# A change to a kernel

A Trainium2 kernel in Tile. Each change is traced through the code before it is run; then its result is given, and at the end why.

## The inputs

From the reference program:

~~~python
D_MODEL = 1024
BATCH = 1
SEQ = 512
DEPTH = 1
HEAD_DIM = 128
HEADS_PER_GROUP = 4
ATTN_GROUPS = ((128, 1), (512, 4), (2048, 16))
N_ATTN_GROUPS = len(ATTN_GROUPS)
ATTN_HEADS = HEADS_PER_GROUP * N_ATTN_GROUPS
ATTN_QK_WIDTH = ATTN_HEADS * HEAD_DIM
ATTN_OUT_WIDTH = HEADS_PER_GROUP * HEAD_DIM
BLOCK = 128
ROPE_THETA = 500000.0
ROPE_DIM = HEAD_DIM // 4
SSM_WIDTH = 512
SSM_GROUP = 16
SSM_GROUPS = SSM_WIDTH // SSM_GROUP
SSM_STATE = 64
DT_MIN = 0.001
DT_MAX = 0.1
D_FF = -(-8 * D_MODEL // (3 * 256)) * 256
PLE_DIM = 256
EPS = 1e-6
IN_WIDTH = 3 * ATTN_QK_WIDTH + SSM_WIDTH + 2 * D_MODEL
kernel_name = "hybrid_dilated_attn_s5_gated_block"
~~~

The reference program's inputs, by name, type and shape:

~~~text
x: float32 [1, 512, 1024]
p: float32 [1, 1, 512, 256]
positions: int32 [1, 512]
g_mix: float32 [1, 1024]
w_in: float32 [1, 1024, 7168]
a_re: float32 [1, 32, 64]
a_im: float32 [1, 32, 64]
log_dt: float32 [1, 32]
b_re: float32 [1, 32, 64, 16]
b_im: float32 [1, 32, 64, 16]
c_re: float32 [1, 32, 16, 64]
c_im: float32 [1, 32, 16, 64]
d_skip: float32 [1, 32, 16]
w_attn_proj: float32 [1, 512, 1024]
w_glu_a: float32 [1, 512, 1024]
w_glu_b: float32 [1, 512, 1024]
w_out: float32 [1, 1024, 1024]
g_ffn: float32 [1, 1024]
w_ffn_gate: float32 [1, 1024, 2816]
w_ffn_up: float32 [1, 1024, 2816]
w_ffn_down: float32 [1, 2816, 1024]
w_ple_gate: float32 [1, 1024, 1024]
w_ple_proj: float32 [1, 256, 1024]
g_final: float32 [1024]
~~~

## The kernel

This version passes the check below. Parts that the changes do not touch are left out, as marked.

~~~python
import math
from contextlib import ExitStack
import numpy as np
import concourse.bass as bass
import concourse.tile as tile
from concourse import mybir
from concourse._compat import with_exitstack
F32 = mybir.dt.float32
F32R = mybir.dt.float32r
I32 = mybir.dt.int32
AF = mybir.ActivationFunctionType
ALU = mybir.AluOpType
AX = mybir.AxisListType
P = 128
T = 512
D = 1024
KD = D // P
NH = 4
NG = 3
HD = 128
QKW = 1536
SSMW = 512
DFF = 2816
PLE = 256
EPS = 1e-6
NEG = -1.0e30
O_U = 3 * QKW
O_GA = O_U + SSMW
O_GS = O_GA + D
SCALE = 1.0 / math.sqrt(HD)
MAGIC = 12582912.0
SLOT = 1024
NG_EARLY = 5
SLACK = 0.8
KINDS = ("scale", "front", "rotary", "first heads", "ssm", "last heads")
C_ID, C_MC, C_MP, C_M1, C_M2, C_E, C_INV, C_SGN, C_N = 0, 128, 256, 384, 512, 640, 656, 657, 658
def make_consts():
# ... lines 38 to 46 left out
    c[:32, C_E:C_E + 16] = np.tile(np.eye(16), (2, 1))
    inv = (500000.0 ** (-np.arange(16) * 2.0 / 32.0)).astype(np.float32)
    c[:, C_INV] = np.tile(inv, 8)
    c[:, C_SGN] = np.tile(np.repeat([-1.0, 1.0], 16), 4)
    return c
def _two_pi_parts():
    rest = 2.0 * math.pi
    parts = []
    for bits in (10, 23):
        q = math.floor(rest * 2.0**bits) / 2.0**bits
        parts.append(q)
        rest -= q
    parts.append(float(np.float32(rest)))
    return parts
TWO_PI = _two_pi_parts()
# ... lines 62 to 67 left out
):
    nc = tc.nc
    ctx.enter_context(tc.manual_schedule())
    pe_now = [0.0]
    ahead_now = [0.0]
    def now():
        return max(pe_now[0], ahead_now[0])
    ready = {}
    def tile_name(ap):
        return getattr(ap, "tensor", ap).name
    def extent(ap):
        t = getattr(ap, "tensor", ap)
        if t is ap or tile_name(ap).startswith(("us", "ks", "ys", "rot", "in_", "out_")):
            return (0, P, 0, 1 << 30)
        pitch = math.prod(t.shape[1:])
        p0, c0 = divmod(ap.offset, pitch)
        return (p0, p0 + ap.ap[0][1], c0, c0 + 1 + sum(abs(s) * (n - 1) for s, n in list(ap.ap)[1:]))
    def mark(ap, at):
        e = extent(ap)
        kept = [r for r in ready.get(tile_name(ap), ())
                if not (e[0] <= r[0][0] and r[0][1] <= e[1] and e[2] <= r[0][2] and r[0][3] <= e[3])]
        ready[tile_name(ap)] = kept + [(e, at)]
    def when(*aps):
        last = 0.0
        for a in aps:
            if hasattr(a, "free_size") and tile_name(a) in ready:
                e = extent(a)
                for r, at in ready[tile_name(a)]:
                    if at > last and r[0] < e[1] and e[0] < r[1] and r[2] < e[3] and e[2] < r[3]:
                        last = at
        return last
    def after(*aps, extra=SLACK):
        return max(0.0, when(*aps) - now() + extra)
    last_read = {}
    def in_psum(ap):
        return tile_name(ap).startswith(("mm", "aux"))
    class Engine:
        def __init__(self, eng, fixed, per, per1):
            self.eng, self.fixed, self.per, self.per1 = eng, fixed, per, per1
            self.free, self.last, self.func = 0.0, 0.0, None
        def __getattr__(self, name):
# ... lines 109 to 111 left out
            def call(dst, *args, **kw):
                per = self.per1 if name in ("tensor_scalar", "tensor_copy", "memset") else self.per
                ins = [a for a in (*args, *kw.values()) if hasattr(a, "free_size")]
                start = max(self.free, pe_now[0], when(*ins),
                            *(last_read.get(tile_name(a), 0.0) for a in ins if in_psum(a)))
                if name == "activation" and args[1] not in (AF.Copy, AF.Square, self.func):
                    self.func = args[1]
                    start += 1.3
                shared = self is pool or self is dve and sum(not in_psum(a) for a in ins) > 1
                cost = self.fixed + per * max(dst.free_size(), ins[0].free_size() if "reduce" in name else 0)
                if shared:
                    other = dve if self is pool else pool
                    if other.free > start:
                        start += 0.4 * other.last
                        if self is dve:
                            other.free += cost
                self.free, self.last = start + cost, cost
                mark(dst, self.free + 0.15)
                for a in ins:
                    if in_psum(a):
                        last_read[tile_name(a)] = self.free + 0.15
                return fn(dst, *args, **kw)
            return call
        def lag(self, extra=0.0):
            return max(0.0, self.free - now() + extra)
    dma_free = [0.0]
    def load(dst, src, eng=nc.sync):
        start = max(dma_free[0], pe_now[0], when(src))
        dma_free[0] = start + max(0.5, src.nbytes() / 3.6e5)
        scattered = tile_name(src).startswith(("us", "ks"))
        mark(dst, dma_free[0] + (6.0 if scattered else 2.0))
        eng.dma_start(dst, src)
    dve = Engine(nc.vector, 0.13, 0.00107, 0.0006)
    pool = Engine(nc.gpsimd, 0.2, 0.0023, 0.0023)
    sca = Engine(nc.scalar, 0.17, 0.00088, 0.00088)
    x, p, w_in = x[0], p[0, 0], w_in[0]
    w_attn_proj, w_glu_a, w_glu_b, w_out = w_attn_proj[0], w_glu_a[0], w_glu_b[0], w_out[0]
    w_ffn_gate, w_ffn_up, w_ffn_down = w_ffn_gate[0], w_ffn_up[0], w_ffn_down[0]
    w_ple_gate, w_ple_proj = w_ple_gate[0], w_ple_proj[0]
    out = out[0]
    x_r = x.rearrange("(i r) d -> r i d", r=4)
    p_r = p.rearrange("(i r) d -> r i d", r=4)
    out_r = out.rearrange("(i r) d -> r i d", r=4)
    cpool = ctx.enter_context(tc.tile_pool(name="cpool", bufs=1))
    wpool = ctx.enter_context(tc.tile_pool(name="wpool", bufs=1))
    psum = ctx.enter_context(tc.tile_pool(name="psum", bufs=1, space=bass.MemoryType.PSUM))
    dram = ctx.enter_context(tc.tile_pool(name="dram", bufs=1, space=bass.MemoryType.DRAM))
    apool = ctx.enter_context(tc.tile_pool(name="apool", bufs=1))
    uid = [0]
    def nm(s):
        uid[0] += 1
        return f"{s}_{uid[0]}"
    banks = {"mm": [], "aux": []}
    bank_free = {}
    def bank(tag):
        name = nm(tag)
        used = banks[tag]
        if len(used) >= 4:
            bank_free[name] = last_read.get(used[-4], 0.0)
        used.append(name)
        return psum.tile([P, 512], F32, tag=tag, name=name, bufs=4)
    def mm_ps():
        return bank("mm")
    def aux_ps():
        return bank("aux")
    def room(n=1):
        used = banks["aux"]
        return max([0.0] + [last_read.get(u, 0.0) - now() for u in used[-4:][:n]])
    chunks = []
    keys = []
    RAW_BUFS, HL_BUFS = 4, 3
    class Weights:
        def __init__(self):
            self.raw = {}
            self.hl = {}
            self.nd = 0
            self.ns = 0
            self.np = 0
        def dma(self):
            i = self.nd
            if i >= len(chunks):
                return
            self.nd += 1
            _, nk, n = chunks[i].shape
            t = wpool.tile([P, SLOT], F32, tag="raw", name=nm("raw"), bufs=RAW_BUFS)
            v = t[:, :nk * n].rearrange("p (k n) -> p k n", n=n)
            load(v, chunks[i])
            self.raw[i] = t
        def split(self):
# ... lines 201 to 209 left out
            hi = wp.tile([P, SLOT], F32R, tag="whi", name=nm("whi"), bufs=4 if end else HL_BUFS)
            lo = wp.tile([P, SLOT], F32R, tag="wlo", name=nm("wlo"), bufs=4 if end else HL_BUFS)
            sca.copy(hi[:, :sz], t[:, :sz])
            def low():
                dve.tensor_sub(lo[:, :sz], t[:, :sz], hi[:, :sz].bitcast(F32))
                while self.nd < min(i + 1 + RAW_BUFS, len(chunks)):
                    self.dma()
            defer(dve, low, hi)
            self.hl[i] = tuple(w[:, :sz].rearrange("p (k n) -> p k n", n=n) for w in (hi, lo))
        def get(self, key, more=1):
            i = self.np
            self.np += 1
            assert keys[i] == key, (keys[i], key)
            self.ahead(more)
            wh, wl = self.hl.pop(i)
            if tile_name(wl) not in ready:
                flush(True)
            return wh, wl
        def ahead(self, n):
            while self.ns < min(self.np + n, len(chunks)):
                self.split()
    ws = Weights()
    def wsrc(w, r0, nk, c0, n):
        return w[r0:r0 + nk * P, c0:c0 + n].rearrange("(k p) n -> p k n", p=P)
    def add(key, w, r0, nk, c0, n):
        keys.append(key)
        chunks.append(wsrc(w, r0, nk, c0, n))
    def add_qk(h):
        for g in range(NG):
            for o in (0, QKW, 2 * QKW)[:2 if g else 3]:
                add("qk", w_in, 0, KD, o + (g * NH + h) * HD, HD)
    def add_v(hp, g):
        for k in range(2):
            add("v", w_in, k * 512, 4, 2 * QKW + g * 512 + hp * 256, 256)
    gate_order = [(key, 2 * mp + j) for mp in range(4) for key in ("ga", "gs") for j in range(2)]
    PLAN = (("v", 0, 1), ("u", 0), ("u", 1), ("u", 2), ("u", 3), ("v2",),
# ... lines 246 to 265 left out
    HF = DFF // 2
    NF = HF // P
# ... lines 268 to 281 left out
    held = []
    def defer(eng, fn, *aps):
        held.append((eng, aps, fn))
    def flush(force=False):
        for item in list(held):
            eng, aps, fn = item
            if force or when(*aps) <= max(now(), eng.free):
                held.remove(item)
                fn()
    bg = []
    def spawn(gen, kind, delay=0.0):
        bg.append([now() + delay, gen, kind])
        bg.sort(key=lambda item: KINDS.index(item[2]))
    def tick(limit=3.0, kinds=KINDS, keys=()):
        flush()
        for item in [item for item in bg if item[2] in kinds]:
            while item[0] <= now() and dve.lag() < limit and sca.lag() < limit:
                if keys and done.issuperset(keys):
                    return
                try:
                    item[0] = next(item[1]) + now()
                except StopIteration:
                    bg.remove(item)
                    break
    done = set()
    def drain(*keys, kinds=KINDS):
        while bg and not (keys and done.issuperset(keys)):
            ahead_now[0] = max(now() + 0.05, min(i[0] for i in bg if i[2] in kinds))
            tick(1e9, kinds, keys)
        ahead_now[0] = 0.0
    def pe_step(ps, cost, *aps):
        pe_now[0] = max(pe_now[0], when(*aps), bank_free.get(tile_name(ps), 0.0)) + cost
        mark(ps, pe_now[0] + 0.13)
    def mmf(ps, lhsT, rhs, start=True, stop=True):
        pe_step(ps, max(0.0017 * rhs.free_size() + 0.01, 0.22), lhsT, rhs)
        nc.tensor.matmul(ps, lhsT=lhsT, rhs=rhs, start=start, stop=stop)
    def transpose(ps, src, n=P):
        pe_step(ps, 0.07, src)
        nc.tensor.transpose(ps, src, ident[:n, :n])
    def mm3(ps, lh, ll, rh, rl, start, stop):
        pe_step(ps, 3 * (0.0135 + 0.000417 * rh.free_size()), lh, ll, rh, rl)
        nc.tensor.matmul(ps, lhsT=lh, rhs=rh, start=start, stop=False)
        nc.tensor.matmul(ps, lhsT=lh, rhs=rl, start=False, stop=False)
        nc.tensor.matmul(ps, lhsT=ll, rhs=rh, start=False, stop=stop)
    def gemm(ps, w, c0, act, start=True, stop=True, k0=0):
        wh, wl = w
        ah, al = act
        nk = wh.shape[1]
        for k in range(nk):
            mm3(ps, wh[:, k, c0:c0 + P], wl[:, k, c0:c0 + P], ah[:, k0 + k, :], al[:, k0 + k, :],
                start and k == 0, stop and k == nk - 1)
            if k == 3:
                ws.ahead(2)
            if k < nk - 1:
                tick()
    cpool.tile([P, 136], F32, name="pad")
    cst = cpool.tile([P, C_N], F32, name="cst")
    ident = cst[:, C_ID:C_ID + P]
    ones = cpool.tile([P, 1], F32, name="ones")
    pool.memset(ones, 1.0)
    halfpi = cpool.tile([P, 1], F32, name="halfpi")
    pool.memset(halfpi, math.pi / 2)
    gmix = cpool.tile([P, KD], F32, name="gmix")
    gffn = cpool.tile([P, KD], F32, name="gffn")
    cosT = cpool.tile([P, T], F32, name="cosT")
    sinT = cpool.tile([P, T], F32, name="sinT")
    warm = psum.tile([P, 512], F32, tag="mm", name="warm", bufs=4)
    rs_res = cpool.tile([P, 4], F32, name="rs_res")
    dve.memset(cosT[:, 0:P], 1.0)
    def keep_warm(n):
        for i in range(n):
            nc.tensor.matmul(warm[:, 0:P], lhsT=cosT[:, 0:P], rhs=cosT[:, 0:P], start=True, stop=True)
    keep_warm(5)
    st = cpool.tile([P, 3, 4], F32, name="xstat")
    st_i = cpool.tile([P, 4], I32, name="xstat_i")
    xn = apool.tile([P, 2, KD, T], F32R, tag="A", name="xn")
    xn_hi, xn_lo = xn[:, 0], xn[:, 1]
    def rsqrt(r, v, t, it, eng=dve):
        dve.tensor_scalar(it, v.bitcast(I32), 1, None, op0=ALU.logical_shift_right)
        dve.tensor_scalar(r.bitcast(I32), it, -1.0, 1597463007.0, op0=ALU.mult, op1=ALU.add)
        for _ in range(3):
            if eng is dve and v.shape[1] == 1:
                eng.scalar_tensor_tensor(t, r, v, r, op0=ALU.mult, op1=ALU.mult)
            else:
                eng.tensor_mul(t, r, r)
                eng.tensor_mul(t, t, v)
            eng.tensor_scalar(t, t, -0.5, 1.5, op0=ALU.mult, op1=ALU.add)
            eng.tensor_mul(r, r, t)
    def blocks(ap):
        return ap.rearrange("p (r b i) -> p b r i", r=4, b=4)
    def inner(ap):
        return ap.rearrange("p (b r i) -> p b r i", r=4, b=4)
    def chunked(ap):
        return ap.rearrange("p (r k a) -> p a r k", r=4, a=2)
    mix = ExitStack()
    L3a = mix.enter_context(tc.tile_pool(name="L3a", bufs=1))
    attnF = L3a.tile([P, NH, T], F32, name="attnF")
    yF = L3a.tile([P, 4, T], F32, name="yF")
    def gate_tile():
        return L3a.tile([P, T], F32, tag="gate", name=nm("gate"), bufs=NG_EARLY)
    ssm = ExitStack()
    SP = ssm.enter_context(tc.tile_pool(name="SP", bufs=1, side="right"))
# ... lines 384 to 389 left out
    din = sb_[0:16, 386:418]
    def reduce_angle(eng, ang, t, n, nh, r):
        eng.tensor_scalar(t, ang, 1.0 / (2 * math.pi), MAGIC, op0=ALU.mult, op1=ALU.add)
        eng.tensor_scalar(n, t, -MAGIC, None, op0=ALU.add)
# ... lines 394 to 398 left out
        for c in TWO_PI:
            for m in (nh, n):
                if eng is pool:
                    eng.tensor_scalar(t, m, -c, None, op0=ALU.mult)
                    eng.tensor_add(r, src, t)
                else:
                    eng.scalar_tensor_tensor(r, m, -c, src, op0=ALU.mult, op1=ALU.add)
                src = r
            yield 0.0
        if eng is pool:
            yield after(r, extra=0.0)
        dve.tensor_scalar(r, r, math.pi, -math.pi, op0=ALU.min, op1=ALU.max)
    rot = dram.tile([2, 16, T], F32, name="rot")
    us = dram.tile([SSMW, 8, 64], F32, name="us")
    kscr = [dram.tile([16, 2, 4, 240], F32, name=f"ks{i}") for i in range(4)]
    yscr = [dram.tile([P, 8, 64], F32, name=f"ys{i}") for i in range(4)]
    u2 = SP.tile([P, 32, 64], F32, name="u2")
    pw = SP.tile([P, 2, 16, 9], F32, name="pw")
    ph = SP.tile([P, 2, 16, 64], F32, name="ph")
    rho = SP.tile([P, 16], F32, name="rho")
    Bb = SP.tile([P, 2, 16, 16], F32, name="Bb")
    bblk = SP.tile([P, 2, 4, 2, 16], F32, name="bblk")
    CT = SP.tile([P, 2, 16, 16], F32, name="CT")
    dT = SP.tile([32, 16], F32, name="dT")
    Hp = SP.tile([P, 2, 4, 2, 64], F32, name="Hp")
    kp = SP.tile([32, 4, P], F32, name="kp")
    pos_i = SP.tile([P, 64], F32, tag="BpT", name="pos").bitcast(I32)
    def sp(shape, tag, bufs=1):
        return SP.tile(shape, F32, tag=tag, name=nm(tag), bufs=bufs)
    def sb(shape, tag, bufs=1):
        return L3b.tile(shape, F32, tag=tag, name=nm(tag), bufs=bufs)
    def rescale():
        for k in range(KD + 2):
            if k < KD:
                dve.tensor_mul(xs[k], xs[k], rs_bc)
            if 1 <= k <= KD:
                sca.copy(xn_hi[:, k - 1], xs[k - 1])
            if k > 1:
                dve.tensor_sub(xn_lo[:, k - 2], xs[k - 2], xn_hi[:, k - 2].bitcast(F32))
            yield 0.0
        done.add("scale")
    def rotary_tables():
        G, V = pool, dve
        w = sp([P, 8, 64], "turn")
        ang, at, an, anh, ar = (w[:, i] for i in range(5))
        G.tensor_copy(ang, pos_i)
        G.tensor_scalar(ang, ang, cst[:, C_INV:C_INV + 1], None, op0=ALU.mult)
        yield from reduce_angle(G, ang, at, an, anh, ar)
        yield after(w, extra=0.0)
        sca.activation(w[:, 7], ar, AF.Sin)
        V.scalar_tensor_tensor(at, ar, -1.0, ar, op0=ALU.mult, op1=ALU.max)
        sca.activation(w[:, 6], at, AF.Sin, scale=-1.0, bias=halfpi)
        for i in range(2):
            load(rot[i].rearrange("f (b c) -> b f c", b=8), w[:, 6 + i])
        wide = sp([P, 2, T], "Bp", 2)
        for i in range(2):
            load(wide[:, i], bass.AP(tensor=rot.tensor, offset=rot.offset + 16 * T * i,
                                     ap=[[0, 8], [T, 16], [1, T]]))
        yield after(wide, extra=0.0)
        c, s = (wide[:, i].rearrange("p (i r) -> p r i", r=4) for i in range(2))
        sca.copy(cosT.rearrange("p (r i) -> p r i", r=4), c)
        sca.activation(sinT.rearrange("p (r i) -> p r i", r=4), s, AF.Copy, scale=cst[:, C_SGN:C_SGN + 1])
        done.add("tables")
    def ssm_prep():
        sc = sp([P, 4, 9, 16], "tb").rearrange("p a b c -> p (a b c)")
# ... lines 464 to 474 left out
        ps = aux_ps()
# ... lines 476 to 479 left out
        def new():
            nxt[0] += 1
            return par[:, nxt[0] - 1, :]
# ... lines 483 to 494 left out
        V = dve
# ... lines 496 to 519 left out
        G = pool
# ... lines 521 to 535 left out
        sn, cs = new(), new()
        sca.activation(sn, rr, AF.Sin, scale=0.5)
        V.scalar_tensor_tensor(t, rr, -1.0, rr, op0=ALU.mult, op1=ALU.max)
        sca.activation(cs, t, AF.Sin, scale=-0.5, bias=halfpi)
# ... lines 540 to 605 left out
    def phases():
        G = pool
# ... lines 608 to 631 left out
    def ssm_inputs(q):
        V = dve
# ... lines 634 to 640 left out
        def tmp():
            return sp([P, 4, 9, 16], "tb")[:, :, 0:8]
# ... lines 643 to 674 left out
    def ssm_outputs(q):
        V = dve
# ... lines 677 to 698 left out
        ps = aux_ps()
# ... lines 700 to 709 left out
        for g2 in range(2):
            load(kscr[q][:, g2, :, 112:240], kp[16 * g2:16 * g2 + 16], nc.scalar)
        if q:
            while ("y", q - 1) not in done:
                yield 0.5
        toep = sp([P, 2, 4, P], "Bp", 2)
        front[q][2] = toep
        yield after(kscr[q], extra=0.0)
        k = kscr[q][:, :, :, :]
        load(toep.rearrange("p a g n -> p (a g) n"),
             bass.AP(tensor=k.tensor, offset=k.offset, ap=[[16, 8], [8 * 240, 16], [240, 8], [1, P]]), nc.scalar)
    def ssm_states(q):
        V = dve
        gs = slice(4 * q, 4 * q + 4)
        w = front[q][0]
        pr, pi = ph[:, 0, gs], ph[:, 1, gs]
        d = sp([P, 2, 4, 64], "turn")
        def tmp():
            return sp([P, 4, 9, 16], "tb").rearrange("p a b c -> p (a b c)")[:, 0:256].rearrange("p (g k) -> p g k", g=4)
        tt = tmp()
        V.tensor_mul(d[:, 0], w[:, 0], pr)
        V.tensor_mul(tt, w[:, 1], pi)
        V.tensor_add(d[:, 0], d[:, 0], tt)
        V.tensor_mul(d[:, 1], w[:, 1], pr)
        V.tensor_mul(tt, w[:, 0], pi)
        V.tensor_sub(d[:, 1], d[:, 1], tt)
        yield 0.0
        for i in range(2):
            for g in range(4):
                V.tensor_tensor_scan(w[:, i, g], rho[:, 4 * q + g:4 * q + g + 1].to_broadcast([P, 64]),
                                     d[:, i, g], 0.0, ALU.mult, ALU.add)
        yield 0.0
        n = slice(0, 63)
        tt = tmp()
        for i, (sa, sb2, op) in enumerate(((0, 1, ALU.subtract), (1, 0, ALU.add))):
            V.tensor_mul(d[:, i], w[:, sa], pr)
            V.tensor_mul(tt, w[:, sb2], pi)
            for g2 in range(2):
                sl = slice(64 * g2, 64 * g2 + 64)
                V.tensor_tensor(Hp[sl, i, :, g2, 1:64], d[sl, i, :, n], tt[sl, :, n], op=op)
        done.add(("states", q))
        yield 0.0
    def ssm_y(q):
        yield after(Hp, front[q][2])
        _, Cp, toep = front[q]
        ps = aux_ps()
        for g in range(4):
            o = ps[:, g * P:(g + 1) * P]
            for i in range(2):
                mmf(o, Cp[:, i, g, 1:9, :].rearrange("p d c -> p (d c)"),
                    Hp[:, i, g].rearrange("p a k -> p (a k)"), i == 0, False)
            for g2 in range(2):
                mmf(o[:, g2 * 64:g2 * 64 + 64], toep[:, g2, g], u2[:, 8 * q + 2 * g + g2, :],
                    False, g2 == 1)
        done.add(("y", q))
        y2 = sp([P, 8, 64], "w", 2)
        sca.activation(y2, ps.rearrange("p (g k) -> p g k", k=64), AF.Gelu_apprx_tanh)
        load(yscr[q], y2, nc.scalar)
    def ssm_store(q):
        yield after(yscr[q], extra=0.0)
        for g in range(8):
            load(yF[16 * g:16 * g + 16, q, :].rearrange("c (s k) -> c s k", s=8),
                 yscr[q].rearrange("(s c) g k -> g c s k", c=16)[g], nc.scalar)
    def together(*gens):
        live = [[now(), g] for g in gens]
        while live:
            for item in list(live):
                if item[0] <= now():
                    try:
                        item[0] = now() + next(item[1])
                    except StopIteration:
                        live.remove(item)
                    yield 0.0
            if live:
                yield max(0.0, min(i[0] for i in live) - now())
    def one_by_one(*gens):
        for gen in gens:
            yield from gen
    def ssm_front():
        yield from ssm_prep()
        done.add("prep")
        yield from phases()
        done.add("phases")
    def ssm_main():
        while "prep" not in done or "u" not in done:
            yield 1.0
        yield from together(ssm_inputs(0), ssm_outputs(0))
        while "phases" not in done:
            yield 1.0
        for q in range(4):
            steps = [one_by_one(ssm_states(q), ssm_y(q), ssm_store(q))]
            if q < 3:
                steps += [ssm_inputs(q + 1), ssm_outputs(q + 1)]
            yield from together(*steps)
        done.add("ssm")
# ... lines 805 to 807 left out
    def attention(h):
        V = dve
# ... lines 810 to 819 left out
        ps = aux_ps()
# ... lines 821 to 840 left out
        yield after(q0, q1, q2, extra=0.0)
# ... lines 842 to 851 left out
        done.add(("scores", h))
        def later(ap):
            return blocks(ap)[:, 1:4]
        prev_r = prev.rearrange("p (b r i) -> p b r i", r=4, b=3)
        def comb(E, dst, op):
            E.tensor_tensor(dst, g1, g2, op=op)
            E.tensor_tensor(dst, dst, cur, op=op)
            E.tensor_tensor(later(dst), later(dst), prev_r, op=op)
# ... lines 860 to 862 left out
        ps = aux_ps()
# ... lines 864 to 873 left out
        yield after(st, extra=0.0)
# ... lines 875 to 877 left out
        yield after(st, extra=0.0)
        sca.activation(st[:, 896:1920], st[:, 896:1920], AF.Exp, scale=SCALE)
        dn = sb([P, T], "mx")
        comb(V, dn, ALU.add)
        while (h // 2, 1) not in vt or 2 not in vt:
            yield 1.0
        v1, v2 = attnF[:, h].rearrange("p (r d) -> p r d", r=4), vt[2]
        yield after(st, v0, v1, v2)
        o = aux_ps()
        for r in range(4):
            sl = slice(r * P, (r + 1) * P)
            mmf(o[:, sl], v1[:, r], g1[:, sl], r == 0, False)
            mmf(o[:, sl], v2[:, r, h * P:(h + 1) * P], g2[:, sl], False, False)
        for b in range(4):
            mmf(blocks(o)[:, b], v0[:, b], blocks(cur)[:, b], False, False)
            if b:
                mmf(blocks(o)[:, b], v0[:, b - 1], prev[:, (b - 1) * P:b * P], False, b == 3)
        sca.copy(attnF[:, h], o)
        yield after(dn, extra=-0.5)
        ps = aux_ps()
        for r in range(4):
            transpose(ps[:, r * P:(r + 1) * P], dn[:, r * P:(r + 1) * P])
        V.reduce_sum(mq, ps.rearrange("p (b c) -> p b c", c=P), axis=AX.X)
        V.reciprocal(mq, mq)
        yield after(mq)
        dps = aux_ps()
        for r in range(4):
            transpose(dps[:, r * P:(r + 1) * P], mq[:, r:r + 1].to_broadcast([P, P]))
        V.tensor_mul(attnF[:, h], attnF[:, h], dps)
        done.add(("attention", h))
    swap16 = [(i + 16) % 32 for i in range(32)]
    def rotate(key, dest, view):
        n = 32 * len(dest)
        while "tables" not in done:
            yield 0.3
        yield after(*(t for t, _ in dest), extra=0.0)
        pk = sb([P, T], "pk")[0:n]
        for j, (t, i) in enumerate(dest):
            sca.copy(pk[32 * j:32 * j + 32], t[0:32, i])
        yield after(pk, extra=0.0)
        sh = sb([P, T], "rsh")[0:n]
        dve.stream_shuffle(sh, pk, swap16)
        if view:
            dve.tensor_mul(inner(pk), inner(pk), blocks(cosT[0:n]))
            dve.tensor_mul(inner(sh), inner(sh), blocks(sinT[0:n]))
        else:
            dve.tensor_mul(pk, pk, cosT[0:n])
            dve.tensor_mul(sh, sh, sinT[0:n])
        dve.tensor_add(pk, pk, sh)
        yield after(pk, extra=0.0)
        for j, (t, i) in enumerate(dest):
            sca.copy(t[0:32, i], pk[32 * j:32 * j + 32])
        done.add(key)
    def do_qk(h):
        dest = []
        for g in range(NG):
            if h and g:
                drain(("scores", h - 1), kinds=("rotary", "first heads", "last heads"))
            t = sb([P, 2, T], "qk", 4)
            for i in range(2 if g else 3):
                ps = mm_ps()
                gemm(ps, get("qk"), 0, (xn_hi, xn_lo))
                out = vT[h] if i == 2 else t[:, i]
                if g == 0:
                    sca.copy(inner(out), blocks(ps))
                else:
                    sca.copy(out, ps)
                if i < 2:
                    dest.append((t, i))
                if (g, i) in ((0, 1), (2, 1)):
                    spawn(rotate(("rot", h, g), dest, g == 0), "rotary")
                    dest = []
                if (g, i) == (0, 1):
                    if h:
                        drain(("values", h - 1), kinds=("rotary", "first heads", "last heads"))
                    vT[h] = sb([P, T], "vT")
                tick()
            qk[h, g] = t
    def v_evac(hp, pv, b):
        sca.copy(attnF[:, 2 * hp:2 * hp + 2, b * P:(b + 2) * P].rearrange("p h (b d) -> p b h d", b=2),
                 pv.rearrange("p (b h d) -> p b h d", b=2, h=2))
    def do_v(hp, g):
        pv = [mm_ps(), mm_ps()]
# ... lines 961 to 978 left out
        pv = [mm_ps() for _ in range(4)]
# ... lines 980 to 995 left out
    L3v = mid.enter_context(tc.tile_pool(name="L3v", bufs=1))
    vt2 = L3v.tile([P, 4, 512], F32, name="vt2")
    xus = ExitStack()
    XU = xus.enter_context(tc.tile_pool(name="XU", bufs=1))
    xu = XU.tile([P, 2, KD, T], F32R, name="xu")
    xu_hi, xu_lo = xu[:, 0], xu[:, 1]
# ... lines 1002 to 1016 left out
    nc.sync.dma_start(pos_i, bass.AP(tensor=ps_.tensor, offset=ps_.offset, ap=[[64, 8], [0, 16], [1, 64]]))
# ... lines 1018 to 1028 left out
    tp, tm, nt = {}, {}, [0]
    def turn(r, hb):
        ps = aux_ps()
        for kk in range(4):
            k = hb * 4 + kk
            transpose(ps[:, kk * P:(kk + 1) * P], xts[r][:, k * P:(k + 1) * P])
        tp[r, hb] = ps.rearrange("p (k t) -> p k t", t=P)
    def half(r, hb):
        return slice(None), slice(hb * 4, hb * 4 + 4), slice(r * P, (r + 1) * P)
    def scaled(r, hb):
        g = gmix[:, hb * 4:hb * 4 + 4].unsqueeze(2).to_broadcast([P, 4, P])
        tm[r, hb] = vt2[:, nt[0] % 3].rearrange("p (k t) -> p k t", t=P)
        nt[0] += 1
        dve.tensor_tensor(tm[r, hb], tp[r, hb], g, op=ALU.mult)
    due = {}
    def high(r, hb):
        sca.copy(xu_hi[half(r, hb)], tm[r, hb])
        due[r, hb, 0] = due[r, hb, 1] = sca.free + 0.15
    def low(r, hb):
        dve.tensor_sub(xu_lo[half(r, hb)], tm[r, hb], xu_hi[half(r, hb)].bitcast(F32))
        due[r, hb, 2] = dve.free + 0.15
    def square(r):
        sca.activation(xts[r], xts[r], AF.Square, accum_out=st[:, 0, r:r + 1])
    wv0 = []
    def product(r, kh, part):
        first = r % 2 == 0 and kh == 0 and part == 0
        if first:
            pv0.append(mm_ps())
        o = pv0[r // 2][:, (r % 2) * 256:(r % 2) * 256 + 256]
        sl = slice(r * P, (r + 1) * P)
        a, w = ((xu_hi, 0), (xu_hi, 1), (xu_lo, 0))[part]
        for k in range(4 * kh, 4 * kh + 4):
            pe_now[0] = max(pe_now[0], due[r, kh, part])
            pe_step(o, 0.12, wv0[kh][w])
            nc.tensor.matmul(o, lhsT=a[:, k, sl], rhs=wv0[kh][w][:, k % 4],
                             start=first and k == 0,
                             stop=r % 2 == 1 and kh == 1 and part == 2 and k == KD - 1)
    def weights(n):
        ws.ahead(n)
    ps = mm_ps()
    transpose(ps[:, 0:KD], grow, KD)
    dve.tensor_copy(gmix, ps[:, 0:KD])
    keep_warm(5)
    turn(0, 0)
    turn(0, 1)
    scaled(0, 0)
    scaled(0, 1)
    high(0, 0)
    wv0.append(get("v", 0))
    high(0, 1)
    keep_warm(6)
    low(0, 0)
    flush(True)
    low(0, 1)
    product(0, 0, 0)
    ws.ahead(1)
    turn(1, 0)
    turn(1, 1)
    scaled(1, 0)
    scaled(1, 1)
# ... lines 1089 to 1094 left out
    low(1, 0)
    wv0.append(get("v", 0))
    low(1, 1)
    product(0, 1, 0)
# ... lines 1099 to 1111 left out
    product(1, 1, 2)
    turn(3, 0)
    turn(3, 1)
    scaled(3, 0)
    high(3, 0)
# ... lines 1117 to 1124 left out
    for r in (2, 3):
        for part in range(3):
            product(r, 0, part)
        if r == 2:
            for part in range(3):
                product(r, 1, part)
        else:
            product(3, 1, 0)
            product(3, 1, 1)
    square(2)
    square(3)
    dve.tensor_scalar(st[:, 1], st[:, 0], 1.0 / D, EPS, op0=ALU.mult, op1=ALU.add)
    rsqrt(rs_res, st[:, 1], st[:, 2], st_i)
    product(3, 1, 2)
    xs = [t[:, i] for t, i in ((yF, 0), (yF, 1), (yF, 2), (yF, 3), (vt2, 3), (vt2, 0), (attnF, 2), (attnF, 3))]
    for k in range(KD):
        pool.tensor_add(xs[k], xu_hi[:, k].bitcast(F32), xu_lo[:, k].bitcast(F32))
    spawn(ssm_main(), "ssm")
    spawn(ssm_front(), "front")
    spawn(rotary_tables(), "rotary")
    pu = [mm_ps(), mm_ps()]
    gemm(pu[0], get("u"), 0, (xu_hi, xu_lo))
    ps = aux_ps()
    for r in range(4):
        transpose(ps[:, r * P:(r + 1) * P], rs_res[:, r:r + 1].to_broadcast([P, P]))
    rs_bc = sp([P, 2, 4, 9, 16], "Cp", 2).rearrange("p i g d c -> p (i g d c)")[:, 0:T]
    sca.copy(rs_bc, ps)
    spawn(rescale(), "scale")
    for b in range(4):
        sca.activation(attnF[:, 0:2, b * P:(b + 1) * P],
                       pv0[b // 2][:, (b % 2) * 256:(b % 2) * 256 + 256].rearrange("p (h d) -> p h d", h=2),
                       AF.Copy, scale=rs_res[:, b:b + 1])
    vt[0, 1] = True
    gemm(pu[1], get("u"), 0, (xu_hi, xu_lo))
    def do_u(m):
        if m < 2:
            ps = pu[m]
        else:
            ps = mm_ps()
            gemm(ps, get("u"), 0, (xu_hi, xu_lo))
        usb = sp([P, 8, 64], "w", 2)
        dve.tensor_mul(usb.rearrange("p (a r) k -> p a r k", a=2), chunked(ps), chunked(rs_bc))
        load(us[m * P:(m + 1) * P], usb)
        if m == 3:
            done.add("u")
        tick()
    gate_t = {}
    late = []
    def do_gates(a, b):
        for key, m in gate_order[a:b]:
            ps = mm_ps()
            gemm(ps, get(key), 0, (xn_hi, xn_lo))
            t = late[0]() if late else gate_tile()
            sca.activation(t, ps, AF.Sigmoid)
            gate_t[key, m] = t
            tick()
    def split_act(src, dst):
        for k in range(4):
            yield after(src[:, k], extra=0.0)
            sca.copy(dst[:, 0, k], src[:, k])
            yield after(dst[:, 0, k], extra=0.0)
            dve.tensor_sub(dst[:, 1, k], src[:, k], dst[:, 0, k].bitcast(F32))
    for step in PLAN[1:]:
# ... lines 1188 to 1191 left out
        elif step[0] == "v2":
            do_v2()
            xus.close()
            L3b = mid.enter_context(tc.tile_pool(name="L3b", bufs=1))
# ... lines 1196 to 1200 left out
        else:
            if step[1] == 3:
                drain("prep")
            if step[1] == NG_EARLY:
# ... lines 1205 to 1207 left out
                R = again.enter_context(tc.tile_pool(name="R", bufs=1, side="right"))
                xr = R.tile([P, 4, D], F32, name="xr")
                load(xr, x_r.rearrange("r i d -> i r d"))
                mg = ExitStack()
                GL = mg.enter_context(tc.tile_pool(name="GL", bufs=1, side="right"))
                late.append(lambda: GL.tile([P, T], F32, tag="gate", name=nm("gate"), bufs=16 - NG_EARLY))
                yt = GL.tile([P, 2, 4, T], F32R, name="yt")
                GL.tile([P, 120], F32, name="pad_gl")
                spawn(split_act(yF, yt), "rotary")
            if step[2] == 16:
                drain()
                mid.close()
                M = mg.enter_context(tc.tile_pool(name="M", bufs=1))
                at = M.tile([P, 2, 4, T], F32R, name="at")
# ... lines 1222 to 1224 left out
    mT = apool.tile([P, 2, KD, T], F32R, tag="A", name="mT")
    flush(True)
    for mp in range(4):
# ... lines 1228 to 1237 left out
        for j in range(2):
            m = 2 * mp + j
            gemm(pc[j], wga, j * P, (yt[:, 0], yt[:, 1]))
            t1 = M.tile([P, T], F32, tag="t1", name=nm("t1"), bufs=2)
            dve.tensor_mul(t1, pa[j], gate_t["ga", m])
            t2 = M.tile([P, T], F32, tag="t2", name=nm("t2"), bufs=2)
            sca.activation(t2, pb[j], AF.Sigmoid)
            dve.tensor_mul(t2, pc[j], t2)
            t3 = M.tile([P, T], F32, tag="t3", name=nm("t3"), bufs=1)
# ... lines 1247 to 1253 left out
    L4 = ctx.enter_context(tc.tile_pool(name="L4", bufs=1))
    rs2 = L4.tile([P, T], F32, name="rs2")
    ssq = L4.tile([P, T], F32, name="ssq")
    h1g = L4.tile([P, 2, KD, T], F32R, tag="B", name="h1g")
    h1T = L4.tile([P, KD, T], F32, name="h1T")
    gfin = L4.tile([P, D], F32, name="gfin")
    pool.dma_start(gfin, g_final.partition_broadcast(P))
    pT = L4.tile([P, 2, 2, T], F32R, name="pT")
    pts = []
    for r in range(4):
        pt = L4.tile([P, PLE], F32, tag="pt", name=nm("pt"), bufs=4)
        pool.dma_start(pt, p_r[r])
        pts.append(pt)
    for m in range(KD):
        ps = aux_ps()
# ... lines 1269 to 1271 left out
        ps = mm_ps()
# ... lines 1273 to 1279 left out
        else:
            sq = L4.tile([P, T], F32, tag="sq", name=nm("sq"), bufs=2)
# ... lines 1282 to 1284 left out
    st2 = L4.tile([P, 3, 4], F32, name="st2")
    st2_i = L4.tile([P, 4], I32, name="st2_i")
    def rms2_a():
        ps = aux_ps()
        for b in range(4):
            mmf(ps[:, b:b + 1], ssq[:, b * P:(b + 1) * P], ones[:, 0:1])
        dve.tensor_scalar(st2[:, 0], ps[:, 0:4], 1.0 / D, EPS, op0=ALU.mult, op1=ALU.add)
        rsqrt(st2[:, 1], st2[:, 0], st2[:, 2], st2_i)
    def rms2_b():
        ps = aux_ps()
        for b in range(4):
            transpose(ps[:, b * P:(b + 1) * P], st2[:, 1, b:b + 1].to_broadcast([P, P]))
        sca.copy(rs2, ps)
    fp = ExitStack()
    R2 = fp.enter_context(tc.tile_pool(name="R2", bufs=1, side="right"))
    act = R2.tile([P, 2, NF, T], F32R, name="act")
    R2.tile([P, 120], F32, name="pad_r2")
    h2 = apool.tile([P, 2, KD, T], F32R, tag="A", name="h2")
    late = None
    for hf in range(2):
        for f in range(NF):
# ... lines 1306 to 1313 left out
            tg = R2.tile([P, T], F32, tag="tg", name=nm("tg"), bufs=2)
            tu = R2.tile([P, T], F32, tag="tu", name=nm("tu"), bufs=2)
# ... lines 1316 to 1330 left out
        if hf == 1:
            late = L4.tile([P, 2, 4, D], F32, tag="B", name="late")
            h3, proj = late[:, 0], late[:, 1]
            for c in range(2):
                wph, wpl = get("pp")
                cs = slice(512 * c, 512 * c + 512)
                for r in range(4):
                    sl = slice(r * P, (r + 1) * P)
                    ps = aux_ps()
                    for k in range(2):
                        mm3(ps, pT[:, 0, k, sl], pT[:, 1, k, sl], wph[:, k, :], wpl[:, k, :], k == 0, k == 1)
                    sca.copy(proj[:, r, cs], ps)
        for m in range(KD):
            ps = mm_ps()
            gemm(ps, get("dn"), 0, (act[:, 0], act[:, 1]), stop=False)
            gemm(ps, get("dn"), 0, (act[:, 0], act[:, 1]), start=False, k0=6)
            dve.tensor_add(h1T[:, m], h1T[:, m], ps)
            if hf == 1:
                sca.copy(h2[:, 0, m], h1T[:, m])
                dve.tensor_sub(h2[:, 1, m], h1T[:, m], h2[:, 0, m].bitcast(F32))
    fp.close()
    L6 = ctx.enter_context(tc.tile_pool(name="L6", bufs=1))
    L6.tile([P, 192], F32, name="pad6")
    ssf = L6.tile([P, 4, 4], F32, name="ssf")
    fst = L6.tile([P, 4, 4], F32, name="fst")
    fst_i = L6.tile([P, 4], I32, name="fst_i")
    sq_ = L6.tile([P, 1], F32, name="sq_")
    def finish(c0, n, r, pv, pt_, last=False):
        cs = slice(c0, c0 + n)
        part = ssf[:, r, parts[r]:parts[r] + 1]
        parts[r] += 1
        sg = L6.tile([P, 512], F32, tag="sg", name=nm("sg"), bufs=3)[:, 0:n]
        sca.activation(sg, pv, AF.Sigmoid)
        dve.tensor_mul(sg, sg, proj[:, r, cs])
        dve.tensor_add(h3[:, r, cs], sg, pt_)
        jk = L6.tile([P, 512], F32, tag="jk", name=nm("jk"), bufs=2)[:, 0:n]
        if c0 + n == D and last:
            sca.activation(sq_[:, 0:1], ones, AF.Sqrt)
            dve.scalar_tensor_tensor(jk, h3[:, r, cs], 1.0, h3[:, r, cs], op0=ALU.mult, op1=ALU.mult, accum_out=part)
        else:
            sca.activation(jk, h3[:, r, cs], AF.Square, accum_out=part)
        if not last:
            pool.tensor_mul(h3[:, r, cs], h3[:, r, cs], gfin[:, cs])
        return part
    def gate_part(ps, r, kh, w, cols, start, stop):
        sl = slice(r * P, (r + 1) * P)
        for kk in range(2):
            k = 2 * kh + kk
            mm3(ps, h2[:, 0, k, sl], h2[:, 1, k, sl], w[0][:, kk, cols], w[1][:, kk, cols],
                start and kk == 0, stop and kk == 1)
            flush()
    def back(ps, k0, n, r):
        for k in range(n):
            transpose(ps[:, k * P:(k + 1) * P], h1T[:, k0 + k, r * P:(r + 1) * P])
    parts = [0, 0, 0, 0]
    every = slice(0, 512)
    pv = [mm_ps() for _ in range(4)]
    ph_ = [aux_ps() for _ in range(4)]
    for kh in range(4):
        w = get("pg")
        for r in range(4):
            gate_part(pv[r], r, kh, w, every, kh == 0, kh == 3)
            if kh == 1:
                back(ph_[r], 0, 4, r)
            if r == 1:
                ws.ahead(min(kh + 2, 4))
            if kh == 3:
                finish(0, 512, r, pv[r], ph_[r])
    def root2(r):
        ss, v, rs, t1 = (fst[:, i, r:r + 1] for i in range(4))
        sca.activation(t1, v, AF.Sqrt)
        dve.tensor_scalar(ss, v, -0.5, None, op0=ALU.mult)
        dve.reciprocal(rs, t1)
        dve.tensor_scalar(t1, rs, rs, ss, op0=ALU.mult, op1=ALU.mult)
        dve.tensor_scalar(rs, t1, 1.5, rs, op0=ALU.add, op1=ALU.mult)
        return rs
    def rsqrt1(r):
        _, v, rs, t1 = (fst[:, i, r:r + 1] for i in range(4))
        it = fst_i[:, r:r + 1]
        dve.tensor_scalar(it, v.bitcast(I32), 1, None, op0=ALU.logical_shift_right)
        dve.tensor_scalar(rs.bitcast(I32), it, -1.0, 1597463007.0, op0=ALU.mult, op1=ALU.add)
        dve.tensor_scalar(v, v, -0.5, None, op0=ALU.mult)
        for _ in range(3):
            dve.tensor_scalar(t1, rs, rs, v, op0=ALU.mult, op1=ALU.mult)
            dve.tensor_scalar(rs, t1, 1.5, rs, op0=ALU.add, op1=ALU.mult)
        return rs
    def mean(r, part):
        dve.tensor_scalar(fst[:, 1, r:r + 1], part, 1.0 / D, fst[:, 0, r:r + 1], op0=ALU.mult, op1=ALU.add)
    def write_out(r, part):
        mean(r, part)
        rs = rsqrt1(r)
        sca.activation(h3[:, r, 0:512], h3[:, r, 0:512], AF.Copy, scale=rs)
        load(out_r[r][:, 0:512], h3[:, r, 0:512])
        dve.tensor_scalar(h3[:, r, 512:D], h3[:, r, 512:D], rs, None, op0=ALU.mult)
        load(out_r[r][:, 512:D], h3[:, r, 512:D])
    wl = []
    before = None
    for r in range(4):
        for c0, n in ((512, 512),) if r < 3 else ((512, 256), (768, 256)):
            pt_ = aux_ps()[:, 0:n]
            back(pt_, c0 // P, n // P, r)
            ps = mm_ps()[:, 0:n]
            for kh in range(4):
                if len(wl) <= kh:
                    wl.append(get("pg"))
                gate_part(ps, r, kh, wl[kh], slice(c0 - 512, c0 - 512 + n), kh == 0, kh == 3)
            if c0 + n == D:
                ss = fst[:, 0, r:r + 1]
                dve.reduce_sum(ss, ssf[:, r, 0:parts[r]], axis=AX.X)
                dve.tensor_scalar(ss, ss, 1.0 / D, EPS, op0=ALU.mult, op1=ALU.add)
            part = finish(c0, n, r, ps, pt_, r == 3)
            if before:
                write_out(*before)
            before = (r, part) if c0 + n == D else None
    mean(*before)
    rs = root2(3)
    sca.activation(h3[:, 3, 0:512], h3[:, 3, 0:512], AF.Copy, scale=rs)
    load(out_r[3][:, 0:512], h3[:, 3, 0:512], nc.scalar)
    dve.scalar_tensor_tensor(h3[:, 3, 512:D], h3[:, 3, 512:D], rs, gfin[:, 512:D], op0=ALU.mult, op1=ALU.mult)
    load(out_r[3][:, 512:D], h3[:, 3, 512:D])
_INS = ["x", "p", "positions", "g_mix", "w_in", "a_re", "a_im", "log_dt", "b_re", "b_im", "c_re", "c_im",
        "d_skip", "w_attn_proj", "w_glu_a", "w_glu_b", "w_out", "g_ffn", "w_ffn_gate", "w_ffn_up",
        "w_ffn_down", "w_ple_gate", "w_ple_proj", "g_final"]
_OUTS = [((1, 512, 1024), "float32")]
def kernel(**inputs):
    import numpy as _np
    import concourse.bacc as _bacc
    import concourse.tile as _tile
    from concourse import mybir as _mybir
    from concourse.bass_utils import run_bass_kernel_spmd as _run
    nc = _bacc.Bacc("TRN2", target_bir_lowering=False, num_devices=1)
    arrays, args = {}, []
    data = {name: _np.ascontiguousarray(inputs[name]) for name in _INS}
    data["consts"] = make_consts()
    for name, a in data.items():
        arrays[f"in_{name}_dram"] = a
        args.append(nc.dram_tensor(f"in_{name}_dram", a.shape, _mybir.dt.from_np(a.dtype), kind="ExternalInput").ap())
    for i, (shape, dtype) in enumerate(_OUTS):
        dt = _mybir.dt.from_np(_np.dtype(dtype))
        args.append(nc.dram_tensor(f"out_{i}_dram", shape, dt, kind="ExternalOutput").ap())
# ... lines 1471 to 1476 left out
~~~

## The check

Each version is built for the chip and then run in the instruction-level simulator with its race detector on. The run must end, and the outputs must be finite and agree with the reference within bounds. A version can fail by a data race, a semaphore race, a deadlock, NaN or inf, wrong values, a read of memory that it has not written, or a refusal by the build. The simulator fills memory that was never written with NaN and refuses most reads of bytes that still belong to an earlier tile. Tile gives a tile its slot at its first write; tiles of one tag take their slots in the order in which the code first writes them, while other ready work may be reordered; a deadlock over slots is found when the kernel is built. The race detector takes semaphore waits and drains, with what follows from them, as order. Queue order serves between TensorE's matmuls and transposes, except in the row-tile case below; on another engine it does not order a compute instruction's write after an earlier compute instruction's read, whatever the distance. It also counts as data races, when nothing orders them, two engines on one PSUM bank and 32-partition quadrant, reads included; two matmuls from different row tiles of one tiling mode into one bank and quadrant; and two Pool instructions in which different Q7 cores both read or both write the same 16 partitions, the cores being counted from each operand's start partition. A wait on an engine's compute instruction covers its earlier compute instructions. Most reads of SBUF or PSUM bytes last written under another tensor's name are refused, padding included.

## Change 1, to the kernel above

~~~diff
--- before.py
+++ after.py
@@ -140,6 +140,8 @@
         dma_free[0] = start + max(0.5, src.nbytes() / 3.6e5)
         scattered = tile_name(src).startswith(("us", "ks"))
         mark(dst, dma_free[0] + (6.0 if scattered else 2.0))
+        if eng is nc.scalar:
+            sca.free = max(sca.free, pe_now[0]) + 0.4
         eng.dma_start(dst, src)
     dve = Engine(nc.vector, 0.13, 0.00107, 0.0006)
     pool = Engine(nc.gpsimd, 0.2, 0.0023, 0.0023)
@@ -428,8 +430,10 @@
     def sb(shape, tag, bufs=1):
         return L3b.tile(shape, F32, tag=tag, name=nm(tag), bufs=bufs)
     def rescale():
+        xs = [t[:, i] for t, n in ((yF, 4), (vt2, 4)) for i in range(n)]
         for k in range(KD + 2):
             if k < KD:
+                dve.tensor_add(xs[k], xu_hi[:, k].bitcast(F32), xu_lo[:, k].bitcast(F32))
                 dve.tensor_mul(xs[k], xs[k], rs_bc)
             if 1 <= k <= KD:
                 sca.copy(xn_hi[:, k - 1], xs[k - 1])
@@ -717,7 +721,7 @@
         yield after(kscr[q], extra=0.0)
         k = kscr[q][:, :, :, :]
         load(toep.rearrange("p a g n -> p (a g) n"),
-             bass.AP(tensor=k.tensor, offset=k.offset, ap=[[16, 8], [8 * 240, 16], [240, 8], [1, P]]), nc.scalar)
+             bass.AP(tensor=k.tensor, offset=k.offset, ap=[[16, 8], [8 * 240, 16], [240, 8], [1, P]]))
     def ssm_states(q):
         V = dve
         gs = slice(4 * q, 4 * q + 4)
@@ -769,7 +773,7 @@
         yield after(yscr[q], extra=0.0)
         for g in range(8):
             load(yF[16 * g:16 * g + 16, q, :].rearrange("c (s k) -> c s k", s=8),
-                 yscr[q].rearrange("(s c) g k -> g c s k", c=16)[g], nc.scalar)
+                 yscr[q].rearrange("(s c) g k -> g c s k", c=16)[g])
     def together(*gens):
         live = [[now(), g] for g in gens]
         while live:
@@ -906,10 +910,12 @@
         V.tensor_mul(attnF[:, h], attnF[:, h], dps)
         done.add(("attention", h))
     swap16 = [(i + 16) % 32 for i in range(32)]
+    turning = []
     def rotate(key, dest, view):
         n = 32 * len(dest)
-        while "tables" not in done:
+        while "tables" not in done or turning:
             yield 0.3
+        turning.append(key)
         yield after(*(t for t, _ in dest), extra=0.0)
         pk = sb([P, T], "pk")[0:n]
         for j, (t, i) in enumerate(dest):
@@ -927,6 +933,7 @@
         yield after(pk, extra=0.0)
         for j, (t, i) in enumerate(dest):
             sca.copy(t[0:32, i], pk[32 * j:32 * j + 32])
+        turning.clear()
         done.add(key)
     def do_qk(h):
         dest = []
@@ -1065,11 +1072,10 @@
                              stop=r % 2 == 1 and kh == 1 and part == 2 and k == KD - 1)
     def weights(n):
         ws.ahead(n)
+    turn(0, 0)
     ps = mm_ps()
     transpose(ps[:, 0:KD], grow, KD)
     dve.tensor_copy(gmix, ps[:, 0:KD])
-    keep_warm(5)
-    turn(0, 0)
     turn(0, 1)
     scaled(0, 0)
     scaled(0, 1)
@@ -1136,9 +1142,6 @@
     dve.tensor_scalar(st[:, 1], st[:, 0], 1.0 / D, EPS, op0=ALU.mult, op1=ALU.add)
     rsqrt(rs_res, st[:, 1], st[:, 2], st_i)
     product(3, 1, 2)
-    xs = [t[:, i] for t, i in ((yF, 0), (yF, 1), (yF, 2), (yF, 3), (vt2, 3), (vt2, 0), (attnF, 2), (attnF, 3))]
-    for k in range(KD):
-        pool.tensor_add(xs[k], xu_hi[:, k].bitcast(F32), xu_lo[:, k].bitcast(F32))
     spawn(ssm_main(), "ssm")
     spawn(ssm_front(), "front")
     spawn(rotary_tables(), "rotary")
@@ -1354,23 +1357,26 @@
     ssf = L6.tile([P, 4, 4], F32, name="ssf")
     fst = L6.tile([P, 4, 4], F32, name="fst")
     fst_i = L6.tile([P, 4], I32, name="fst_i")
-    sq_ = L6.tile([P, 1], F32, name="sq_")
-    def finish(c0, n, r, pv, pt_, last=False):
+    root_ = L6.tile([P, 1], F32, name="root_")
+    def finish(c0, n, r, pv, pt_, between=None):
         cs = slice(c0, c0 + n)
         part = ssf[:, r, parts[r]:parts[r] + 1]
         parts[r] += 1
-        sg = L6.tile([P, 512], F32, tag="sg", name=nm("sg"), bufs=3)[:, 0:n]
+        h = h3[:, r, cs]
+        sg = L6.tile([P, 512], F32, tag="sg", name=nm("sg"), bufs=4)[:, 0:n]
         sca.activation(sg, pv, AF.Sigmoid)
         dve.tensor_mul(sg, sg, proj[:, r, cs])
-        dve.tensor_add(h3[:, r, cs], sg, pt_)
+        dve.tensor_add(h, sg, pt_)
+        if between:
+            between()
         jk = L6.tile([P, 512], F32, tag="jk", name=nm("jk"), bufs=2)[:, 0:n]
-        if c0 + n == D and last:
-            sca.activation(sq_[:, 0:1], ones, AF.Sqrt)
-            dve.scalar_tensor_tensor(jk, h3[:, r, cs], 1.0, h3[:, r, cs], op0=ALU.mult, op1=ALU.mult, accum_out=part)
+        if c0 == 768:
+            sca.activation(root_, ones, AF.Sqrt)
+            dve.scalar_tensor_tensor(jk, h, 1.0, h, op0=ALU.mult, op1=ALU.mult, accum_out=part)
         else:
-            sca.activation(jk, h3[:, r, cs], AF.Square, accum_out=part)
-        if not last:
-            pool.tensor_mul(h3[:, r, cs], h3[:, r, cs], gfin[:, cs])
+            sca.activation(jk, h, AF.Square, accum_out=part)
+        if r < 2 or not c0:
+            pool.tensor_mul(h, h, gfin[:, cs])
         return part
     def gate_part(ps, r, kh, w, cols, start, stop):
         sl = slice(r * P, (r + 1) * P)
@@ -1396,14 +1402,8 @@
                 ws.ahead(min(kh + 2, 4))
             if kh == 3:
                 finish(0, 512, r, pv[r], ph_[r])
-    def root2(r):
-        ss, v, rs, t1 = (fst[:, i, r:r + 1] for i in range(4))
-        sca.activation(t1, v, AF.Sqrt)
-        dve.tensor_scalar(ss, v, -0.5, None, op0=ALU.mult)
-        dve.reciprocal(rs, t1)
-        dve.tensor_scalar(t1, rs, rs, ss, op0=ALU.mult, op1=ALU.mult)
-        dve.tensor_scalar(rs, t1, 1.5, rs, op0=ALU.add, op1=ALU.mult)
-        return rs
+    def mean(r, part):
+        dve.tensor_scalar(fst[:, 1, r:r + 1], part, 1.0 / D, fst[:, 0, r:r + 1], op0=ALU.mult, op1=ALU.add)
     def rsqrt1(r):
         _, v, rs, t1 = (fst[:, i, r:r + 1] for i in range(4))
         it = fst_i[:, r:r + 1]
@@ -1413,18 +1413,30 @@
         for _ in range(3):
             dve.tensor_scalar(t1, rs, rs, v, op0=ALU.mult, op1=ALU.mult)
             dve.tensor_scalar(rs, t1, 1.5, rs, op0=ALU.add, op1=ALU.mult)
-        return rs
-    def mean(r, part):
-        dve.tensor_scalar(fst[:, 1, r:r + 1], part, 1.0 / D, fst[:, 0, r:r + 1], op0=ALU.mult, op1=ALU.add)
-    def write_out(r, part):
-        mean(r, part)
-        rs = rsqrt1(r)
-        sca.activation(h3[:, r, 0:512], h3[:, r, 0:512], AF.Copy, scale=rs)
-        load(out_r[r][:, 0:512], h3[:, r, 0:512])
-        dve.tensor_scalar(h3[:, r, 512:D], h3[:, r, 512:D], rs, None, op0=ALU.mult)
+    def root2(r, meanwhile):
+        ss, v, rs, t1 = (fst[:, i, r:r + 1] for i in range(4))
+        sca.activation(t1, v, AF.Sqrt)
+        meanwhile()
+        dve.tensor_scalar(ss, v, -0.5, None, op0=ALU.mult)
+        dve.reciprocal(rs, t1)
+        dve.tensor_scalar(t1, rs, rs, ss, op0=ALU.mult, op1=ALU.mult)
+        dve.tensor_scalar(rs, t1, 1.5, rs, op0=ALU.add, op1=ALU.mult)
+    def rs_of(r):
+        return fst[:, 2, r:r + 1]
+    def low_half(r):
+        sca.activation(h3[:, r, 0:512], h3[:, r, 0:512], AF.Copy, scale=rs_of(r))
+        load(out_r[r][:, 0:512], h3[:, r, 0:512], nc.scalar if r == 3 else nc.sync)
+    def high_half(r):
+        if r < 2:
+            dve.tensor_scalar(h3[:, r, 512:D], h3[:, r, 512:D], rs_of(r), None, op0=ALU.mult)
+        else:
+            dve.scalar_tensor_tensor(h3[:, r, 512:D], h3[:, r, 512:D], rs_of(r), gfin[:, 512:D],
+                                     op0=ALU.mult, op1=ALU.mult)
         load(out_r[r][:, 512:D], h3[:, r, 512:D])
+    def write_out(r):
+        low_half(r)
+        high_half(r)
     wl = []
-    before = None
     for r in range(4):
         for c0, n in ((512, 512),) if r < 3 else ((512, 256), (768, 256)):
             pt_ = aux_ps()[:, 0:n]
@@ -1438,16 +1450,20 @@
                 ss = fst[:, 0, r:r + 1]
                 dve.reduce_sum(ss, ssf[:, r, 0:parts[r]], axis=AX.X)
                 dve.tensor_scalar(ss, ss, 1.0 / D, EPS, op0=ALU.mult, op1=ALU.add)
-            part = finish(c0, n, r, ps, pt_, r == 3)
-            if before:
-                write_out(*before)
-            before = (r, part) if c0 + n == D else None
-    mean(*before)
-    rs = root2(3)
-    sca.activation(h3[:, 3, 0:512], h3[:, 3, 0:512], AF.Copy, scale=rs)
-    load(out_r[3][:, 0:512], h3[:, 3, 0:512], nc.scalar)
-    dve.scalar_tensor_tensor(h3[:, 3, 512:D], h3[:, 3, 512:D], rs, gfin[:, 512:D], op0=ALU.mult, op1=ALU.mult)
-    load(out_r[3][:, 512:D], h3[:, 3, 512:D])
+            part = finish(c0, n, r, ps, pt_, (lambda r=r: write_out(r - 1)) if 0 < r < 3 else None)
+            if r < 2:
+                mean(r, part)
+                rsqrt1(r)
+            elif r == 2:
+                part2 = part
+            elif c0 == 512:
+                mean(2, part2)
+                rsqrt1(2)
+    mean(3, part)
+    low_half(2)
+    root2(3, lambda: high_half(2))
+    low_half(3)
+    high_half(3)
 _INS = ["x", "p", "positions", "g_mix", "w_in", "a_re", "a_im", "log_dt", "b_re", "b_im", "c_re", "c_im",
         "d_skip", "w_attn_proj", "w_glu_a", "w_glu_b", "w_out", "g_ffn", "w_ffn_gate", "w_ffn_up",
         "w_ffn_down", "w_ple_gate", "w_ple_proj", "g_final"]
~~~

### Trace

1. Hunks in order.
- `load` adds to `sca.free` when the queue is `nc.scalar`; only the issue-time model changes.
- `rescale` builds its own `xs` over yF 0..3 and vt2 0..3 and does the hi+lo add on `dve`.
- The `toep` and `yF` loads move from `nc.scalar` to the default `nc.sync`.
- `rotate` gains the lock `turning`; tags `pk` and `rsh` are inside it.
- `turn(0, 0)` moves ahead of the gmix transpose, and one `keep_warm(5)` goes.
- The outer `xs` and eight Pool adds go.
- `finish`: `sg` goes to 4 bufs, `root_` is new, `between` is new, and gfin is applied under a new condition.
- The tail is split into `low_half`, `high_half`, `mean`, `rsqrt1` and `root2(meanwhile)`.

2. `load` uses `sca`, which is assigned further down. Is it bound before the first call? `sca = Engine(...)` directly follows the function, and the first printed calls come much later through `Weights` or the generators. The new value moves the emission order of generators, so ordering has to be argued below from waits in the generators and not from luck in the model.

3. `rescale`: does each xs hold the right value? At k=0 the DVE adds xu_hi[0]+xu_lo[0] into yF[0] and multiplies by rs_bc. At k=1 the same happens for yF[1], and `sca.copy(xn_hi[:, 0], xs[0])` follows. At k=4 xs[4] is vt2[0]; at k=7 it is vt2[3]; k=8 copies xs[7], subtracts into xn_lo[6]; k=9 finishes xn_lo[7]. Each slot is written before it is read. The xu parts are written by `high` and `low` before the spawn. All operands are views in SBUF starting at partition 0, so the two-input quadrant hazard does not arise.

4. Are vt2 1 and 2 free? `scaled` used `nt[0] % 3`; eight calls end on slots 0 (seventh) and 1 (eighth), with slot 2 last used by the sixth. Their readers `high` and `low` must be emitted before `spawn(rescale(), "scale")`, since the products and `pool`-free region that follow need xu complete. Tile then adds the write-after-read waits. The square reads of `xts` also precede. attnF 2 and 3 are merely no longer used here.

5. Can `rescale` be overtaken by `do_v2`, which fills vt2, or by `xus.close()`, which ends xu? The body of `do_v2` is left out, so no drain can be quoted. The old version already kept xs[4] and xs[5] in vt2[3] and vt2[0], so it already needed emission before that evacuation. By the model, one k costs about three DVE operations of 0.68, near 2 µs, so 16 to 17 µs in all. After the spawn come the gemms for pu[1], u2 and u3, each 24 matmuls at about 0.227, near 5.4 µs, and then the v2 product. `KINDS` puts "scale" first, and `tick` lets it run whenever the lags are below 3. The added 5.4 µs of DVE work fits before a v2 evacuation, which follows its own matmuls. No printed line shows it overtaken; the exact guard stays unseen.

6. rs_bc sits in tag "Cp" with 2 bufs. Could a third Cp tile claim its slot first? In the printed code `ssm_main` waits for "u" before `ssm_inputs(0)`, and `ssm_inputs(1)` comes after `phases`; `rescale` and `do_u` have both used rs_bc long before. The yF store likewise waits on `ssm_y(0)`.

7. `toep` on sync: can the queue block weight loads for ever? The load needs the kscr writes, emitted just before, and a free Bp slot. The lines `while ("y", q - 1) not in done: yield 0.5` stand before the tile is made, so toep 2 comes after y1 and hence after y0's last read. Every wait points to something emitted earlier, so the PE work it depends on has its weights earlier on the sync queue. No cycle forms. Two DMAs on different queues are not ordered, as the Trainium skill's page "DMA: Bandwidth & Descriptors" says; only the completion semaphore counts, and Tile supplies it for the kscr and yscr DRAM tiles just as for `rot`.

8. `rotate` lock. First caller: tables done and `turning` empty, so it appends its key and proceeds. A second yields 0.3 and retries. Can the holder be stuck? Its yields are only `after(...)`, finite model times, and `turning.clear()` comes after the final `sca.copy`. The drains in `do_qk` use kinds that include "rotary", and `drain` advances `ahead_now` to the next wake-up, so the holder always runs there. Between the test and the append there is no yield, so two holders cannot exist. With `pk` at one buffer the lock also ensures that a later pk is first written after the earlier one's last reader is emitted.

9. The start: `turn(0, 0)` needs xts[0] and ident only, and takes the first aux bank. The gmix transpose takes an mm bank, after `warm`. `scaled(0, 0)` still follows `dve.tensor_copy(gmix, ...)`. The later `keep_warm(6)` writes `warm` in its own bank, and pv0 brings mm to four tiles, so no slot is recycled before the last warm matmul.

10. `finish`: gfin accounting. Low halves: c0=0, so `not c0` holds for all four rows, on Pool. High halves: r=0 and 1 get it on Pool; r=2 and 3 skip it and `high_half` multiplies by gfin for r≥2. Each element is scaled once. The Square reads h before that Pool multiply, ordered by Tile. The sum parts: rows 0..2 have two, row 3 has three; `reduce_sum` takes the earlier ones and `mean` adds the last.

11. Tail order. r=0: mean, rsqrt1(0). r=1: `between` calls write_out(0), then mean and rsqrt1(1). r=2: write_out(1), and part2 is kept. r=3, c0=512: mean(2, part2) and rsqrt1(2). r=3, c0=768: nothing, then mean(3, part), low_half(2), root2(3). Does `rs_of(r)` exist before each use? fst index 2 is written by `rsqrt1` or by root2's last line before each half. fst[:, 0, 2] was written at r=2 and is untouched since. In root2, `high_half(2)` writes no fst column, so t1 from the Sqrt survives. The lambda binds `r=r` and is called at once.

12. Is `root_` legal and harmless? ones and root_ are [P,1] SBUF tiles; the warm Sqrt is followed only by Copy, which the Trainium skill's ScalarE LUT page places in every set. PSUM: `ps` and `pt_` are read before `between`, which touches no PSUM, so bank recycling is unchanged.

13. Space: `sg` adds 2048 bytes, in a pool opened after `fp.close()` released act (2*11*2048 = 45056 bytes) plus tg and tu. The total cannot be formed, since `split`'s pool is partly left out, and the growth is small.

14. Weighing. The riskiest access is `rescale` now reading xu and writing vt2 1 and 2, closed in the printed lines only by its "scale" priority and the v2 need the old vt2 slots already imposed. Slot deadlock from shifted emission comes second, and the lock plus the `("y", q - 1)` wait answer the printed cases. No failing line was reached, so the forecast is that the version passes.

Verdict before the run: it passes the check (chance of passing: 80 in 100).

### Result

The version passed the check. It also gave the right result on a Trainium2 chip.

## Why change 1 passed

A near version deadlocked:

~~~text
DeadlockException: Deadlock detected!
Tile pk_118_1185 (needed by I-1186, InstTensorCopy from kernel.py::133) is waiting for a slot of tag 'pk' of pool 'L3b' (bufs=1); all of that tag's slots are held by pk_107_1122.
Tile raw_127_1234 (needed by I-1235, InstDMACopy from kernel.py::145) is waiting for a slot of tag 'raw' of pool 'wpool' (bufs=4); all of that tag's slots are held by raw_104_1064, raw_112_1140, raw_117_1177, raw_99_1019.
If the tiles on a line above must be live at the same time, raise bufs= for their tag or give some of them another tag.
  line 1484, in kernel: with _tile.TileContext(nc) as tc:
~~~

From that version to this one:

~~~diff
--- before.py
+++ after.py
@@ -911,8 +911,10 @@
         done.add(("attention", h))
     swap16 = [(i + 16) % 32 for i in range(32)]
+    turning = []
     def rotate(key, dest, view):
         n = 32 * len(dest)
-        while "tables" not in done:
+        while "tables" not in done or turning:
             yield 0.3
+        turning.append(key)
         yield after(*(t for t, _ in dest), extra=0.0)
         pk = sb([P, T], "pk")[0:n]
@@ -932,4 +934,5 @@
         for j, (t, i) in enumerate(dest):
             sca.copy(t[0:32, i], pk[32 * j:32 * j + 32])
+        turning.clear()
         done.add(key)
     def do_qk(h):
~~~

The easiest place to break is tag `pk` of pool `L3b`. `sb([P, T], "pk")` takes the default `bufs=1`, and `rotate` is a generator that yields between its first write of `pk` and its last read, `sca.copy(t[0:32, i], pk[32 * j:32 * j + 32])`.

Without the lock, a second `rotate` can be resumed during one of those yields and emit its own first write, `sca.copy(pk[32 * j:32 * j + 32], t[0:32, i])`. That write waits for the slot. The slot's release waits for the first generator's final copies, which are issued later on the same ScalarE queue, and `tc.manual_schedule()` holds each engine to the order in which the kernel wrote its instructions. The two wait on each other.

The near version shows this: `pk_118_1185`, needed by I-1186, waits while `pk_107_1122` holds the slot. The `raw_127_1234` line is likely a knock-on, since `sca.copy` in `split` reads the raw tiles on the blocked queue.

Now `while "tables" not in done or turning:` and `turning.append(key)` admit one holder, and `turning.clear()` comes only after the last copies are emitted. The kernel before the change had the same `rotate` without the lock. Its emission order evidently did not interleave two holders, but no printed line guaranteed that.

The trace in hindsight. Step 8 decided it: it found that no yield stands between the test and the append, and that a later `pk` is first written after the earlier one's last reader is emitted. That is the real cause, although step 14 ranked slot deadlock only second.

Step 12 is false: "the warm Sqrt is followed only by Copy". After `low_half(2)`'s Copy, `root2` issues `sca.activation(t1, v, AF.Sqrt)`, and a Copy follows that.

Step 5 rested on the left-out `do_v2` and the time model, step 6 on the left-out users of tag "Cp", step 7 on a general claim of emission order, and step 13 on a total that cannot be formed. The pass settles these for this emission order only.

To carry over. When a change shifts the emission order of generators that share a tag with one buffer, check that a later generator cannot emit its first write of that tag while an earlier one has yielded before emitting its last read.
